# A change to a kernel

A Trainium2 kernel in raw Bass. Each change is traced through the code before it is run; then its result is given, and at the end why.

## The inputs

From the reference program:

~~~python
D_MODEL = 1024
BATCH = 1
SEQ = 512
DEPTH = 2
CHUNK = 64
HEAD_DIM = 64
ROPE_THETA = 10000.0
EPS = 1e-6
NEG = -1e30
SWA_WINDOW = 128
SWA_CHUNKS = SWA_WINDOW // CHUNK
SWA_Q_HEADS = 8
SWA_KV_HEADS = 2
SWA_GROUP = SWA_Q_HEADS // SWA_KV_HEADS
SWA_WIDTH = SWA_Q_HEADS * HEAD_DIM
SWA_KV_WIDTH = SWA_KV_HEADS * HEAD_DIM
SSM_WIDTH = 256
SSM_GROUP_CH = 16
SSM_GROUPS = SSM_WIDTH // SSM_GROUP_CH
SSM_STATE = 64
SSM_DT_MIN = 1e-3
SSM_DT_MAX = 1e-1
FOX_HEADS = 4
FOX_WIDTH = FOX_HEADS * HEAD_DIM
FOX_BLOCK = 128
MIX_WIDTH = SWA_WIDTH + SSM_WIDTH + FOX_WIDTH
D_FF = 2816
IN_SIZES = (SWA_WIDTH, SWA_KV_WIDTH, SWA_KV_WIDTH, SSM_WIDTH, FOX_WIDTH, FOX_WIDTH, FOX_WIDTH, FOX_HEADS)
IN_WIDTH = sum(IN_SIZES)
IN_SPLITS = tuple(int(s) for s in np.cumsum(IN_SIZES)[:-1])
MIX_SPLITS = (SWA_WIDTH, SWA_WIDTH + SSM_WIDTH)
kernel_name = "hymba_swa_s5_fox_macaron_trunk"
~~~

The reference program's inputs, by name, type and shape:

~~~text
x: float32 [1, 512, 1024]
norm_gains: float32 [2, 6, 1024]
ffn1_gate: float32 [2, 1024, 2816]
ffn1_up: float32 [2, 1024, 2816]
ffn1_down: float32 [2, 2816, 1024]
w_in: float32 [2, 1024, 1796]
swa_sinks: float32 [2, 8]
ssm_lambda_re: float32 [2, 16, 64]
ssm_lambda_im: float32 [2, 16, 64]
ssm_log_dt: float32 [2, 16]
ssm_b_re: float32 [2, 16, 64, 16]
ssm_b_im: float32 [2, 16, 64, 16]
ssm_c_re: float32 [2, 16, 16, 64]
ssm_c_im: float32 [2, 16, 16, 64]
ssm_d: float32 [2, 256]
ssm_glu_w: float32 [2, 256, 256]
ssm_glu_b: float32 [2, 256]
fox_f_bias: float32 [2, 4]
mix_norm_gain: float32 [2, 1024]
w_out: float32 [2, 1024, 1024]
ffn2_gate: float32 [2, 1024, 2816]
ffn2_up: float32 [2, 1024, 2816]
ffn2_down: float32 [2, 2816, 1024]
~~~

## The kernel

This version passes the check below. Parts that the changes do not touch are left out, as marked.

~~~python
from contextlib import ExitStack
import numpy as np
import concourse.bass as bass
from concourse import mybir
F32 = mybir.dt.float32
F32R = mybir.dt.float32r
BF16 = mybir.dt.bfloat16
I32 = mybir.dt.int32
ALU = mybir.AluOpType
ACT = mybir.ActivationFunctionType
AX = mybir.AxisListType
P = 128
SEQ = 512
# ... lines 14 to 17 left out
KD = D_MODEL // P
KF = D_FF // P
# ... lines 20 to 33 left out
NCH = SEQ // CL
# ... lines 35 to 43 left out
RAW_SLOTS, SPLIT_SLOTS = 4, 2
N_GU, N_DOWN, N_IN, N_OUT = 2 * KF, 2 * KD, 16, KD
U_GU1 = 0
U_DOWN1 = U_GU1 + N_GU
U_IN = U_DOWN1 + N_DOWN
U_OUT = U_IN + N_IN
U_GU2 = U_OUT + N_OUT
U_DOWN2 = U_GU2 + N_GU
U_LAYER = U_DOWN2 + N_DOWN
# ... lines 53 to 55 left out
X_SIG, X_QA, X_ROT = 2, 3, 4
assert all(u % RAW_SLOTS == 0 for u in (U_DOWN1, U_IN, U_OUT, U_GU2, U_DOWN2, U_LAYER))
# ... lines 58 to 61 left out
N_COLS = len(COLS)
N_AHEAD = TILE["vc0"]
IN_BANK0 = (0, 6, 8)
IN_BANK1 = (1, 7) + tuple(range(N_AHEAD, N_COLS))
CUM0 = 96
ITEMS = [("swa", j, None, i, list(range(max(0, i - 1), i + 1))) for j in range(SWA_PAIRS) for i in range(TOK)]
ITEMS += [("fox", h // 2, h, i, list(range(i + 1))) for h in range(FOX_HEADS) for i in range(TOK)]
N_ITEMS = len(ITEMS)
N_PAIRS = SWA_PAIRS + FOX_PAIRS
def units_of(m):
    return (m, 1) if m < TILE["fc"] else (m, 2) if m == TILE["fc"] else (m + 1, 1)
def bank_of(m):
    if m in IN_BANK0:
        return 0, IN_BANK0.index(m)
    if m in IN_BANK1:
        return 1, IN_BANK1.index(m)
    return {2: 2, 3: 3, 4: 5, 5: 6}[m], None
def gu_slot(u):
    return (0, X_SIG, 1, X_QA)[u] if u < 4 else u % 2
def in_slot(u):
    return (0, X_SIG, X_QA, X_QA, 1)[u] if u < 5 else (u + 1) % 2
# ... lines 83 to 89 stand in the diff
    pi = s % 3
    half = pi == 1 and i in (2, 3)
    slot = in_slot(i) if pi == 1 else gu_slot(i)
    since = ((2, 4, 3, 4, 5, 5, 2) if pi == 1 else (2, 4, 3, 4, 4, 3))[i]
    return (s // 3) * U_LAYER + STAGE_UNIT[pi] + i, slot, KD // 2 * (half and i == 3), KD // 2 if half and i == 2 else KD, since
def third(s):
    return (2, 3) if s % 3 == 1 else (2,)
def fourth(s):
    return 4 if s % 3 == 1 else 3
def last_item(pr):
    return (pr + 1) * TOK if pr < SWA_PAIRS else SWA_PAIRS * TOK + (pr - SWA_PAIRS + 1) * 2 * TOK
K_ID, K_CAUSAL, K_SWA, K_COS, K_SIN = 0, 128, 256, 512, 1024
K_ALL = 1536
R_GAIN, R_MIX, R_GLUB = 0, 96, 112
R_A = 116
# ... lines 105 to 121 left out
def build(nc, x, norm_gains, ffn1_gate, ffn1_up, ffn1_down, w_in, swa_sinks, lam_re, lam_im, log_dt,
# ... lines 123 to 129 left out
    with ExitStack() as ctx:
        def sb(name, shape, dt=F32):
            return ctx.enter_context(nc.sbuf_tensor(name, shape, dt))
        def sem(name):
            return ctx.enter_context(nc.semaphore(name))
        hT = sb("hT", [P, KD, SEQ])
        xl = sb("xl", [P, KD, SEQ], F32R)
        with ExitStack() as alias:
            yF = alias.enter_context(nc.sbuf_tensor("yF", [P, KD, SEQ], F32))
        xh = sb("xh", [P, KD, SEQ], F32R)
        raw = sb("raw", [P, RAW_SLOTS, KH, P])
        wh = sb("wh", [P, SPLIT_SLOTS, KH, P], F32R)
# ... lines 142 to 165 left out
        with ExitStack() as inside:
            Hh = inside.enter_context(nc.sbuf_tensor("Hh", [P, KF, SEQ], F32R))
            Hl = inside.enter_context(nc.sbuf_tensor("Hl", [P, KF, SEQ], F32R))
        with ExitStack() as setup:
            def at(name, shape):
                return setup.enter_context(nc.sbuf_tensor(name, shape, F32))
# ... lines 172 to 195 left out
        with ExitStack() as alias:
            yM = alias.enter_context(nc.sbuf_tensor("yM", [P, KD, SEQ], F32))
        kz = sb("kz", [P, 4, SEQ])
        with ExitStack() as alias:
            cmat = alias.enter_context(nc.sbuf_tensor("cmat", [P, 2, ST, P], F32))
# ... lines 201 to 207 left out
        yB = sb("yB", [P, 2, SEQ])
        sb("tmat_rest", [P, 2, SEQ])
        with ExitStack() as alias:
            whr = alias.enter_context(nc.sbuf_tensor("whr", [P, KD, P], F32R))
            wlr = alias.enter_context(nc.sbuf_tensor("wlr", [P, KD, P], F32R))
        rot = sb("rot", [P, 4, SEQ])
        gst = sb("gst", [P, 2, SEQ])
        hst = sb("hst", [P, 2, SEQ])
        u8 = sb("u8", [P, GROUPS, NCH])
        prob = sb("prob", [P, PROBS, SEQ])
        probT = sb("probT", [P, 2, SEQ])
        gluw = sb("gluw", [P, 2, 2 * P])
        branch_r = [hst[:, 0, :], hst[:, 1, :], gst[:, 0, :]]
        ps = [ctx.enter_context(nc.psum_tensor(f"ps{b}", [P, SEQ], F32)) for b in range(8)]
# ... lines 222 to 228 stand in the diff
        w_hi = sem("weight_hi_ready")
        w_split = sem("weight_split_ready")
        unit_done = sem("unit_multiplied")
        gu_free = sem("gate_up_banks_free")
        si_v = sem("silu_step_by_vector")
        si_a = sem("silu_step_by_scalar")
        h_full = sem("ffn_inside_ready")
        h_hi = sem("ffn_inside_hi_ready")
        h_lo = sem("ffn_inside_split_ready")
        sq_rdy = sem("square_of_output_ready")
        yv = sem("gained_output_ready")
        yn = sem("normed_output_ready")
        y_used = sem("output_bank_used")
        post_sum = sem("post_norm_sum_ready")
# ... lines 243 to 253 left out
        x_hi = sem("input_tile_hi_ready")
        x_rdy = sem("input_tile_split_ready")
# ... lines 256 to 289 left out
        proj_free = [sem(f"projection_bank{i}_free") for i in range(2)]
# ... lines 291 to 310 left out
        s_exp = sem("score_exp_ready")
# ... lines 312 to 322 left out
        br_r = sem("branch_rstd_ready")
# ... lines 324 to 329 left out
        def w_high(slot, k0, k1):
            return wh[:, slot, k0:k1, :] if slot < SPLIT_SLOTS else (whx, whq, whr)[slot - SPLIT_SLOTS][:, k0:k1, :]
        def w_low(slot, k0, k1):
            return wl[:, slot, k0:k1, :] if slot < SPLIT_SLOTS else (wlx, wlq, wlr)[slot - SPLIT_SLOTS][:, k0:k1, :]
        def w_tile(high, slot, k):
            return (w_high if high else w_low)(slot, k, k + 1).rearrange("p a n -> p (a n)")
        @block.sync
        def _(sp):
# ... lines 338 to 350 left out
            def load(n, slot, dst, src):
                sp.wait_ge(w_split, n + 1)
                sp.sem_inc(sp_gate, 1)
                sp.dma_start(dst, src).then_inc(landed[slot], 16)
            def columns(w, l, c0):
                return w[bass.ds(l, 1), :, c0].rearrange("a (k p) f -> p (a k) f", p=P)
            def ffn_loads(l, base_gu, base_down, gate, up, down):
                with sp.Fori(0, KF // 2) as j:
                    for i in range(4):
                        load(l * U_LAYER + j * 4 + base_gu + i, i, raw[:, i, 0:KD, :],
                             columns((gate, up)[i % 2], l, bass.ds(j * (2 * P) + (i // 2) * P, P)))
                with sp.Fori(0, KD // 2) as j:
                    for i in range(4):
                        rows = slice((i % 2) * KH * P, (i % 2 + 1) * KH * P)
                        load(l * U_LAYER + j * 4 + base_down + i, i, raw[:, i, :, :],
                             down[bass.ds(l, 1), rows, bass.ds(j * (2 * P) + (i // 2) * P, P)]
                             .rearrange("a (k p) f -> p (a k) f", p=P))
            def mixer_params(l):
                sp.wait_ge(y_used, l * (3 * KD) + KD + 2)
                sp.dma_start(view2(cosr[:, :, :]), const[:, K_COS:K_ALL]).then_inc(m_load, 16)
                sp.dma_start(gluw[:, :, :], glu_w[bass.ds(l, 1)].rearrange("a (k p) n -> p (a k) n", p=P)).then_inc(m_load, 16)
            for l in range(DEPTH):
                ffn_loads(l, U_GU1, U_DOWN1, ffn1_gate, ffn1_up, ffn1_down)
                for m, (_, c0) in enumerate(COLS):
# ... lines 375 to 378 left out
                    for h in range(nu):
                        u = u0 + h
                        load(l * U_LAYER + U_IN + u, u % 4, raw[:, u % 4, 0:nk, :],
                             w_in[bass.ds(l, 1), h * nk * P:(h + 1) * nk * P, c0:c0 + P]
                             .rearrange("a (k p) f -> p (a k) f", p=P))
                with sp.Fori(0, N_OUT // 4) as j:
                    for i in range(4):
                        load(l * U_LAYER + j * 4 + U_OUT + i, i, raw[:, i, 0:KD, :],
# ... lines 387 to 394 left out
        def _(pe):
            pe.sem_inc(unit_done, SPLIT_SLOTS)
            pe.wait_ge(s_in, 16 * 8)
            pe.wait_ge(s_in2, 16)
            for k in range(KD):
                if k == 7:
                    pe.wait_ge(h_new, 1)
                for t in range(TOK):
                    mm = pe.transpose(ps[1 + k % 7][:, t * P:(t + 1) * P],
                                      yF[:, 2 * t + k // 4, (k % 4) * P:(k % 4 + 1) * P], ident[:, :])
                mm.then_inc(s_xt, 1)
                if k == 0:
                    pe.wait_ge(s_set, 1)
                    pe.transpose(ps[0][:, 0:R_A], sig[0:R_A, 0, 0:P], ident[0:R_A, 0:R_A]).then_inc(s_set2, 1)
                    pe.transpose(ps[0][:, P:P + R_B], sig[0:R_B, 1, 0:P], ident[0:R_B, 0:R_B]).then_inc(s_set2, 1)
            def three(bank, slot, kw, kx, first, last):
                pe.matmul(bank, w_tile(True, slot, kw), xh[:, kx, :], start=first, stop=False)
                pe.matmul(bank, w_tile(True, slot, kw), xl[:, kx, :], start=False, stop=False)
                return pe.matmul(bank, w_tile(False, slot, kw), xh[:, kx, :], start=False, stop=last)
            def unit_x(n, slot, bank, k0=0, nk=KD):
                pe.wait_ge(w_split, n + RAW_SLOTS + 1)
# ... lines 416 to 436 stand in the diff
                    if step == len(FIRST) - 2:
                        pre_norm(s)
                    for u in us_:
                        if u not in seen:
                            seen.add(u)
                            pe.wait_ge(w_split, cols[u][0] + RAW_SLOTS + 1)
                    for k in ks:
                        pe.wait_ge(x_hi, xn * KD + k + 1)
                        for u in us_:
                            bank = ps[u][:, :]
                            pe.matmul(bank, w_tile(True, cols[u][1], k), xh[:, k, :], start=(k == 0), stop=False)
                            pe.matmul(bank, w_tile(False, cols[u][1], k), xh[:, k, :], start=False, stop=False)
                        pe.wait_ge(x_rdy, xn * KD + k + 1)
                        for u in us_:
                            mm = pe.matmul(ps[u][:, :], w_tile(True, cols[u][1], k), xl[:, k, :], start=False, stop=(k == KD - 1))
                            if k == KD - 1:
                                mm.then_inc(unit_done, cols[u][2])
# ... lines 454 to 456 left out
            def post_norm(dn):
                pe.wait_ge(y_used, dn + KD + 1)
# ... lines 459 to 461 left out
            def ssm_matrix(l, step):
                if step >= 2:
                    pe.wait_ge(z_ev, l * STEPS + step - 1)
                bank = ps[SET_BANK[step % 2]]
                if step == 0:
                    pe.wait_ge(z_bc, (l + 1) * (16 * 9))
                    for ri in range(2):
                        for T in range(2):
                            mm = pe.transpose(bank[:, (ri * 2 + T) * P:(ri * 2 + T + 1) * P], cnat[:, ri, T, :], ident[:, :])
                elif step <= 4:
                    pe.wait_ge(z_vd, l * 12 + 6)
                    ri, th = (step - 1) // 2, (step - 1) % 2
                    for t in range(4):
                        mm = pe.transpose(bank[:, t * P:(t + 1) * P],
                                          bbd[:, ri, th * 4 + t, :, :].rearrange("p i c -> p (i c)"), ident[:, :])
                else:
                    pe.wait_ge(z_ev, l * STEPS + step)
                    for t in range(ST):
                        for ri in range(2):
                            for h in range(2):
                                r = slice(64 * h, 64 * h + 64)
                                mm = pe.matmul(ps[SET_BANK[h]][:, t * 16:t * 16 + 16],
                                               bbd[r, ri, t, :, :].rearrange("p i c -> p (i c)"),
                                               cT[r, ri, t, :], start=(ri == 0), stop=(ri == 1), skip_group_check=True)
                                if t == ST - 1 and ri == 1 and h == 0:
                                    mm.then_inc(g_mm, 1)
                mm.then_inc(z_mm, 1)
            def ffn(l, base_gu, base_down, f_ffn, d_base):
                pi = 2 * f_ffn
                tiles = l * (2 * KF) + f_ffn * KF
                n0 = l * U_LAYER + base_gu
                pe.wait_ge(gu_free, tiles + 2)
                first_four([(n0 + i, gu_slot(i), 1) for i in range(4)], l * 4 + STAGE_X[pi], l * 3 + pi)
                for u in range(4, 8):
                    if u == 6:
                        pe.wait_ge(pre_r, l * 3 + pi + 1)
                    unit_x(n0 + u, gu_slot(u), ps[2 * gu_pair(u // 2) + u % 2][:, :])
                def four(j, step_of, first=False):
                    for i in range(4):
                        if i % 2 == 0:
                            pe.wait_ge(gu_free, tiles + 3 + i // 2 if first else j * 2 + (tiles + i // 2 + 1))
                        unit_x(j * 4 + (n0 + i), gu_slot(4 + i), ps[2 * (i // 2) + i % 2][:, :])
# ... lines 504 to 515 left out
                def down_pair(j, peeled):
                    for i in range(4):
                        n = j * 4 + (l * U_LAYER + base_down + i)
                        if i % 2 == 0:
                            pe.wait_ge(y_used, j * 2 + (l * (3 * KD) + d_base + i // 2 + 1))
                        pe.wait_ge(w_split, n + RAW_SLOTS + 1)
                        if peeled and i < 2:
                            pe.wait_ge(h_lo, l * (2 * KF) + f_ffn * KF + (i + 1) * KH)
                        bank = ps[DOWN[i // 2]][:, :]
                        slot = down_slot(i)
                        for k in range(KH):
                            f = (i % 2) * KH + k
                            pe.matmul(bank, wh[:, slot, k, :], Hh[:, f, :], start=(f == 0), stop=False)
                            pe.matmul(bank, wh[:, slot, k, :], Hl[:, f, :], start=False, stop=False)
                            mm = pe.matmul(bank, wl[:, slot, k, :], Hh[:, f, :], start=False, stop=(f == KF - 1))
                        mm.then_inc(unit_done, 1)
# ... lines 532 to 535 left out
            def mixer(l):
                base = l * U_LAYER + U_IN
                def bank_free(m):
                    b, place = bank_of(m)
                    if place is not None:
                        pe.wait_ge(proj_free[b], l * len((IN_BANK0, IN_BANK1)[b]) + place + 1)
                def project(m):
# ... lines 543 to 545 left out
                    for h in range(nu):
                        unit_x(base + u0 + h, in_slot(u0 + h), ps[b][:, :], h * (KD // nu), KD // nu)
                def project_half(m, half):
                    b, place = bank_of(m)
                    u = units_of(m)[0]
                    if half == 0:
                        bank_free(m)
                        pe.wait_ge(w_split, base + u + RAW_SLOTS + 1)
                    for k in range(half * (KD // 2), (half + 1) * (KD // 2)):
                        mm = three(ps[b][:, :], in_slot(u), k, k, k == 0, k == KD - 1)
                    if half:
                        mm.then_inc(unit_done, 1)
                def values(v):
                    pe.wait_ge(vt_rdy, l * 3 + v + 1)
                    if v:
                        pe.wait_ge(pt_rdy, l * N_ITEMS + VALUES_AT[v] - LAG_T + 1)
                    for t in range(TOK):
                        mm = pe.transpose(ps[PT_BANK][:, t * P:(t + 1) * P], vT[:, t * P:(t + 1) * P], ident[:, :])
                    mm.then_inc(vt_mm, 1)
                def ssm_in():
# ... lines 566 to 568 left out
                    for t in range(ST):
                        for h in range(2):
                            for ri in range(2):
                                mm = pe.matmul(ps[BU_BANK[ri]][64 * h:64 * h + 64, t * NCH:(t + 1) * NCH],
                                               vmat[:, ri, t, 64 * h:64 * h + 64], u8[:, 2 * t + h, :],
                                               start=True, stop=True, skip_group_check=True)
                    mm.then_inc(bu_mm, 1)
# ... lines 576 to 585 left out
                def ssm_out():
                    pe.wait_ge(hs_rdy, l + 1)
                    for t in range(ST):
                        for ri in range(2):
                            for h in range(2):
                                r = slice(64 * h, 64 * h + 64)
                                mm = pe.matmul(ps[Y_BANK[h]][:, t * NCH + 1:(t + 1) * NCH], cmat[r, ri, t, :],
                                               hst[r, ri, t * NCH:(t + 1) * NCH - 1],
                                               start=False, stop=(ri == 1), skip_group_check=True)
                                if t == ST - 1 and ri == 1:
                                    mm.then_inc(sy_mm if h else o_mm, 1)
                def scores(n):
                    kind, j, h, i, keys = ITEMS[n]
                    g = l * N_ITEMS + n
                    if n >= 2:
                        pe.wait_ge(s_exp, g - 1)
                    bank = ps[S_BANK[n % 2]]
                    k0, nk = keys[0] * P, len(keys) * P
                    if kind == "swa":
                        if i == 0:
                            pe.wait_ge(qk_rdy, l * (1 + SWA_PAIRS) + 2 + j)
                        for a in range(2):
                            o = bank[:, a * 2 * P:a * 2 * P + nk]
                            pe.matmul(o, qa[:, j, i * P:(i + 1) * P], kz[:, 2 * (j // 2) + a, k0:k0 + nk],
                                      start=True, stop=False, skip_group_check=True)
                            mm = pe.matmul(o, identb[:, :], maskb[:, 3 * P - nk:3 * P],
                                           start=False, stop=True, skip_group_check=True)
                    else:
# ... lines 614 to 616 left out
                        pe.matmul(bank[:, 0:nk], qf[0:HD + 2, h, i * P:(i + 1) * P], kf[0:HD + 2, h, k0:k0 + nk],
                                  start=True, stop=False, skip_group_check=True)
                        mm = pe.matmul(bank[:, nk - P:nk], identb[:, :], maskb[:, 0:P],
                                       start=False, stop=True, skip_group_check=True)
                    mm.then_inc(s_mm, 1)
                def turn(n):
                    kind, j, h, i, keys = ITEMS[n]
                    g = l * N_ITEMS + n
# ... lines 625 to 631 left out
                    for a in range(2 if kind == "swa" else 1):
                        for b in range(len(keys)):
                            mm = pe.transpose(ps[PT_BANK][:, c * P:(c + 1) * P],
                                              prob[:, n % PROBS, a * 2 * P + b * P:a * 2 * P + (b + 1) * P], ident[:, :])
                            c += 1
                    mm.then_inc(pt_mm, 1)
                def attend(n):
                    kind, j, h, i, keys = ITEMS[n]
                    g = l * N_ITEMS + n
                    pe.wait_ge(pt_rdy, g + 1)
                    pr = j if kind == "swa" else SWA_PAIRS + j
                    if n == 0:
                        pe.wait_ge(proj_free[0], (l + 1) * len(IN_BANK0) + 1)
# ... lines 645 to 647 left out
                    for a in (range(2) if kind == "swa" else [h % 2]):
                        for b, kt in enumerate(keys):
# ... lines 650 to 653 left out
                            mm = pe.matmul(ps[PV_BANK][64 * a:64 * a + 64, i * P:(i + 1) * P], v,
# ... lines 655 to 657 left out
                    mm.then_inc(pv_mm, 1)
                def branch_sum(b):
                    pe.wait_ge(b_add, l * 4 + (3, 4)[b])
                    if b == 0:
                        pe.wait_ge(bu_free, l + 1)
                    else:
                        pe.wait_ge(gl_lg, l * 2 + 1)
                    pe.matmul(ps[BRANCH[b][0]][:, :], ones[:, :], acc[:, :], start=True, stop=True).then_inc(b_mm, 1)
                def fox_sum(d):
                    pe.wait_ge(b_sq, l * KD + d + 1)
                    pe.matmul(ps[BRANCH[2][0]][:, :], ones[:, :], sq[:, d % 2, :], start=(d == 6), stop=(d == 7)).then_inc(b_mm, 1)
                def glu():
                    pe.wait_ge(y_ld, (l + 1) * 16)
                    for m in range(2):
                        for k in range(2):
# ... lines 673 to 678 stand in the diff
                           l * 4 + STAGE_X[1], l * 3 + 1)
                for m in range(4, N_AHEAD):
                    project(m)
                    if m == SSM_IN_AHEAD:
                        ssm_in()
                    if m == TILE["va"] + 2:
                        values(0)
                for s in range(N_ITEMS + LAG_PV):
                    if s == SSM_OUT_AT - 2:
                        ssm_direct()
                    if s == SSM_OUT_AT:
                        ssm_out()
                    if s < N_ITEMS:
                        scores(s)
                    if s in PROJECT_AT:
                        project_half(PROJECT_AT[s], 0)
                    if s - 1 in PROJECT_AT:
                        project_half(PROJECT_AT[s - 1], 1)
                    if LAG_T <= s < N_ITEMS + LAG_T:
                        turn(s - LAG_T)
                    if s >= LAG_PV:
                        attend(s - LAG_PV)
                    if s in VALUES_AT:
# ... lines 702 to 723 stand in the diff
                mixer(l)
                ffn(l, U_GU2, U_DOWN2, 1, 2 * KD)
            for half in range(2):
                pe.wait_ge(h_new, KD + DEPTH * 3 * KD - (4 if half == 0 else 0))
                for t in range(TOK):
                    for k in range(4):
                        mm = pe.transpose(ps[2 * t + half][:, k * P:(k + 1) * P],
                                          hT[:, 4 * half + k, t * P:(t + 1) * P], ident[:, :])
                    mm.then_inc(s_row, 1)
        @block.scalar
        def _(act):
            for k in range(KD):
                act.wait_ge(s_xt, k + 1)
                act.activation(hT[:, k, :], ps[1 + k % 7][:, :], ACT.Copy).then_inc(h_new, 1)
            act.activation(maskb[:, :], full[:, 0, 0:K_COS - K_CAUSAL], ACT.Copy).then_inc(act_c, 1)
# ... lines 739 to 749 left out
            def split(n, q, slot4, slot, nk, occupant=2, k0=0):
                act.wait_ge(landed[slot4], q * 16 + 16)
                act.wait_ge(unit_done, n + SPLIT_SLOTS + 1 - occupant)
                act.activation(w_high(slot, k0, nk), raw[:, slot4, 0:nk - k0, :], ACT.Copy).then_inc(w_hi, 1)
            def split_unit(n, slot, nk=KD, occupant=2, k0=0):
                split(n, n // 4, n % 4, slot, nk, occupant, k0)
            def split_ahead(s, i):
                n, slot, k0, k1, since = ahead(s, i)
                split_unit(n, slot, k1, since, k0)
# ... lines 759 to 770 left out
            def pre_norm(s):
                l, pi = s // 3, s % 3
                for d in range(KD):
                    act.wait_ge(h_new, s * KD + d + 1)
                    act.activation(xh[:, d, :], hT[:, d, :], ACT.Copy,
                                   scale=prm[:, bass.ds(l * 48 + STAGE_GAIN[pi] * KD + d, 1)]).then_inc(x_hi, 1)
# ... lines 777 to 784 left out
            def square_out(dn, last_unit, bank):
                act.wait_ge(unit_done, last_unit + SPLIT_SLOTS + 1)
                act.wait_ge(y_used, dn + 1)
                act.activation(sq[:, bank % 2, :], ps[bank][:, :], ACT.Square).then_inc(sq_rdy, 1)
            def ssm_matrix(l, step):
                act.wait_ge(z_mm, l * STEPS + step + 1)
                bank = ps[SET_BANK[step % 2]]
                if step == 0:
                    for ri in range(2):
                        for h in range(2):
                            r = slice(64 * h, 64 * h + 64)
                            src = bank[r, ri * 2 * P:(ri + 1) * 2 * P].rearrange("p (t g c) -> p t g c", g=2, c=16)
                            last = act.activation(cT[r, ri, :, :], src[:, :, h, :], ACT.Copy, scale=-1.0 if ri else 1.0)
                            last.then_inc(z_ev if ri and h else act_c, 1)
                elif step <= 4:
# ... lines 800 to 803 left out
                    act.activation(evict[:, step % 2, :], bank[:, :], ACT.Copy).then_inc(z_ev, 1)
# ... lines 805 to 810 left out
            def ffn(l, base_gu, base_down, f_ffn, d_base):
# ... lines 812 to 825 left out
                n0 = l * U_LAYER + base_gu
                for f in range(4):
                    if f >= 2:
                        split_unit(n0 + 6 + f, gu_slot(6 + f))
                    sigmoid(tiles + f)
                    if f < 2:
                        split_unit(n0 + 6 + f, gu_slot(6 + f))
                    if f == 0:
                        act.wait_ge(unit_done, n0 + 3 + SPLIT_SLOTS + 1)
                    high(tiles + f, f % 2, bass.ds(f, 1))
                def four(j, step_of, i0=0, free=None):
                    for i in range(i0, 4):
# ... lines 838 to 856 left out
                def down_pair(j, peeled):
                    for i in range(4):
                        n = j * 4 + (l * U_LAYER + base_down + i)
                        split(n, j + (l * U_LAYER + base_down) // 4, i, down_slot(i), KH)
# ... lines 861 to 863 left out
                        if i % 2 == 1 and not (peeled and i == 1):
                            square_out(j * 2 + (l * (3 * KD) + d_base + i // 2 - 1), n - 2, DOWN[1 - i // 2])
# ... lines 866 to 872 left out
                square_out(l * (3 * KD) + d_base + KD - 1, l * U_LAYER + base_down + N_DOWN - 1, DOWN[1])
            def mixer(l):
                base = l * U_LAYER + U_IN
                def swap(m, r):
                    act.wait_ge(unit_done, base + units_of(m)[0] + SPLIT_SLOTS + 1)
# ... lines 878 to 896 left out
                for u in range(5, N_AHEAD + 3):
                    if u > 6:
                        split_unit(base + u, in_slot(u))
# ... lines 900 to 907 left out
                def exps(n):
                    kind, j, h, i, keys = ITEMS[n]
                    act.wait_ge(s_max, l * N_ITEMS + n + 1)
                    nk = len(keys) * P
                    b = n % PROBS
                    if kind == "swa":
# ... lines 914 to 918 left out
                        for a in range(2):
                            act.activation(stat[:, b, 4 + a:5 + a],
                                           sinks[:, bass.ds(l, 1), 2 * j + a:2 * j + a + 1].rearrange("p a h -> p (a h)"),
                                           ACT.Exp, bias=stat[:, b, a:a + 1]).then_inc(s_exp if a else act_c, 1)
                    else:
                        act.activation(prob[:, b, 0:nk], ps[S_BANK[n % 2]][:, 0:nk], ACT.Exp,
                                       bias=stat[:, b, 0:1], accum_out=stat[:, b, 2:3]).then_inc(s_exp, 1)
                def turned(n):
                    kind, j, h, i, keys = ITEMS[n]
                    g = l * N_ITEMS + n
# ... lines 929 to 933 left out
                def pair_out(pr):
                    act.wait_ge(pv_mm, l * N_ITEMS + last_item(pr))
# ... lines 936 to 956 left out
                def branch_root(b):
                    bank, _, _, width = BRANCH[b]
# ... lines 959 to 962 left out
                    root(ps[bank][:, :], width, branch_r[b], br_ln, l * 3 + b + 1, br_r)
                def x_high(d):
                    act.wait_ge(x_full, l * KD + d + 1)
                    act.activation(xh[:, d, :], full[:, d % 2, :], ACT.Copy).then_inc(x_hi, 1)
                for s in range(N_ITEMS + LAG_PV):
                    if LAG_T <= s < N_ITEMS + LAG_T:
                        turned(s - LAG_T)
                    if s < N_ITEMS:
# ... lines 971 to 976 left out
                    if s - 2 in PROJECT_AT and PROJECT_AT[s - 2] + 2 < N_COLS:
                        u = units_of(PROJECT_AT[s - 2] + 2)[0]
                        split_unit(base + u, in_slot(u))
# ... lines 980 to 985 left out
                                           ACT.Copy).then_inc(y0_rdy, 1)
                    if s in SQUARE_AT:
                        square(SQUARE_AT[s])
                    if s - 1 in GELU_AT:
                        T = GELU_AT.index(s - 1)
                        act.wait_ge(gl_v, l * 6 + 2 * T + 1)
                        sigmoid_of(sig[:, 1, :], 2.0 * GELU_C, l * 12 + 3 * T)
                    if s in (20, 21):
                        m = s - 20
                        act.wait_ge(gl_lg, l * 2 + m + 1)
                        sigmoid_of(gst[:, m, :], 1.0, l * 12 + 6 + 3 * m)
                    if s == 22:
                        branch_root(0)
                    if s == 27:
# ... lines 1000 to 1026 stand in the diff
            for l in range(DEPTH):
                pre_norm(l * 3)
                ffn(l, U_GU1, U_DOWN1, 0, 0)
                post_norm(l * 3)
                pre_norm(l * 3 + 1)
                mixer(l)
                post_norm(l * 3 + 1)
                pre_norm(l * 3 + 2)
                ffn(l, U_GU2, U_DOWN2, 1, 2 * KD)
                post_norm(l * 3 + 2)
            for half in range(2):
                for t in range(TOK):
                    act.wait_ge(s_row, half * TOK + t + 1)
                    if half == 0 and t == 0:
                        act.wait_ge(h_new, KD + DEPTH * 3 * KD)
                    act.activation(yF[:, 2 * t + half, :], ps[2 * t + half][:, :], ACT.Copy).then_inc(s_rowc, 1)
        @block.vector
        def _(dve):
# ... lines 1045 to 1050 left out
            dve.sem_inc(w_split, RAW_SLOTS)
            dve.sem_inc(gu_free, 2)
            dve.sem_inc(y_used, 2)
            dve.sem_inc(proj_free[0], 1)
            dve.sem_inc(proj_free[1], 1)
# ... lines 1056 to 1110 left out
            def low(n, slot4, slot, nk, k0=0):
                dve.wait_ge(w_hi, n + 1)
                V.tensor_tensor(w_low(slot, k0, nk), raw[:, slot4, 0:nk - k0, :],
                                w_high(slot, k0, nk).bitcast(F32), ALU.subtract).then_inc(w_split, 1)
            def low_unit(n, slot, nk=KD, k0=0):
                low(n, n % 4, slot, nk, k0)
            def low_ahead(s, i):
                n, slot, k0, k1, _ = ahead(s, i)
                low_unit(n, slot, k1, k0)
            def x_low(s, d):
                l, pi = s // 3, s % 3
                dve.wait_ge(x_hi, (l * 4 + STAGE_X[pi]) * KD + d + 1)
                V.scalar_tensor_tensor(xl[:, d, :], hT[:, d, :], prm[:, bass.ds(l * 48 + STAGE_GAIN[pi] * KD + d, 1)],
                                       xh[:, d, :].bitcast(F32), ALU.mult, ALU.subtract).then_inc(x_rdy, 1)
# ... lines 1125 to 1132 left out
            def out_last(l, dn, y, d, half, bank, which):
                dve.wait_ge(sq_rdy, dn + 1)
                V.tensor_scalar(y, ps[bank][:, :], prm[:, bass.ds(l * 48 + which * KD + d, 1)], half,
                                ALU.mult, ALU.mult).then_inc(yv, 1)
                dve.wait_ge(yv, dn + 1)
                dve.sem_inc(y_used, 1)
            def out_tile(l, dn, y, d, half, bank, which, first):
                dve.wait_ge(sq_rdy, dn + 1)
                V.tensor_scalar(y, ps[bank][:, :], prm[:, bass.ds(l * 48 + which * KD + d, 1)], half,
                                ALU.mult, ALU.mult).then_inc(yv, 1)
                if first:
                    V.tensor_copy(acc[:, :], sq[:, bank % 2, :]).then_inc(y_used, 1)
                else:
                    dve.wait_ge(y_used, dn + 2)
                    V.tensor_tensor(acc[:, :], acc[:, :], sq[:, bank % 2, :], ALU.add).then_inc(y_used, 1)
# ... lines 1148 to 1163 left out
            def ffn(l, base_gu, base_down, f_ffn, d_base, post_gain):
# ... lines 1165 to 1174 left out
                def times_up(fn, fb, b, n_up):
                    dve.wait_ge(unit_done, n_up + SPLIT_SLOTS + 1)
# ... lines 1177 to 1185 left out
                n0 = l * U_LAYER + base_gu
# ... lines 1187 to 1189 left out
                dve.wait_ge(unit_done, n0 + 1 + SPLIT_SLOTS + 1)
                dve.wait_ge(pre_r, s + 1)
                for f in range(4):
                    fn = tiles + f
                    dve.wait_ge(unit_done, n0 + 2 * f + SPLIT_SLOTS + 1)
                    if f >= 2:
                        low_unit(n0 + 6 + f, gu_slot(6 + f))
                    silu(fn, gu_pair(f), (lambda: low_h(fn - 1, (f - 1) % 2, bass.ds(f - 1, 1))) if f else (lambda: low_ahead(s, 5)))
                    if f < 2:
                        low_unit(n0 + 6 + f, gu_slot(6 + f))
                    times_up(fn, f % 2, gu_pair(f), n0 + 2 * f + 1)
                def powers_step(k):
# ... lines 1202 to 1211 left out
                    step = (lambda: V.tensor_tensor(a, c_i, p_i, ALU.mult), lambda: V.tensor_tensor(b, c_i, p_r, ALU.mult),
# ... lines 1213 to 1216 left out
                def four(j, i0=0, set_up=False):
                    for i in range(i0, 4):
# ... lines 1219 to 1223 left out
                        if i % 2 == 0:
                            dve.wait_ge(unit_done, n - 2 + SPLIT_SLOTS + 1)
# ... lines 1226 to 1238 left out
                def down_pair(j, peeled):
                    for i in range(4):
                        n = j * 4 + (l * U_LAYER + base_down + i)
                        low(n, i, down_slot(i), KH)
                        if peeled and i == 0:
                            dve.wait_ge(unit_done, l * U_LAYER + base_gu + N_GU - 2 + SPLIT_SLOTS + 1)
                            silu(fn, gu_pair(KF - 1), lambda: low_h(fn - 1, 0, bass.ds(KF - 2, 1)))
                            times_up(fn, 1, gu_pair(KF - 1), l * U_LAYER + base_gu + N_GU - 1)
                            low_h(fn, 1, bass.ds(KF - 1, 1))
                        if i % 2 == 1 and not (peeled and i == 1):
                            d = j * 2 + (i // 2 - 1)
                            out_tile(l, d + (l * (3 * KD) + d_base),
                                     yF[:, bass.ds(d, 1), :].rearrange("p a n -> p (a n)"), d, 0.5,
                                     DOWN[1 - i // 2], post_gain, peeled)
# ... lines 1253 to 1259 left out
                out_last(l, l * (3 * KD) + d_base + KD - 1, yF[:, KD - 1, :], KD - 1, 0.5, DOWN[1], post_gain)
            def mixer(l):
                base = l * U_LAYER + U_IN
                mlink = link
                def complete(m):
                    u0, nu = units_of(m)
                    dve.wait_ge(unit_done, base + u0 + nu - 1 + SPLIT_SLOTS + 1)
                def free(m, done=None, count=0):
                    if bank_of(m)[1] is not None:
                        if done is not None:
                            dve.wait_ge(done, count)
                        dve.sem_inc(proj_free[bank_of(m)[0]], 1)
# ... lines 1272 to 1337 left out
                def maxes(n):
# ... lines 1339 to 1341 left out
                    dve.wait_ge(s_mm, l * N_ITEMS + n + 1)
# ... lines 1343 to 1352 left out
                def norms(n):
# ... lines 1354 to 1356 left out
                    dve.wait_ge(s_exp, l * N_ITEMS + n + 1)
# ... lines 1358 to 1369 left out
                def x_tile(d):
                    b = 0 if d < 4 else 1 if d < 6 else 2
                    src = qa[:, d, :] if d < 4 else yB[:, d - 4, :] if d < 6 else qf[:, 2 * (d - 6), :]
                    dve.wait_ge(br_r, l * 3 + b + 1)
                    if d >= 2:
                        dve.wait_ge(x_rdy, (l * 4 + 2) * KD + d - 1)
                    V.scalar_tensor_tensor(full[:, d % 2, :], src, prm[:, bass.ds(R_MIX + l * 8 + d, 1)],
                                           branch_r[b], ALU.mult, ALU.mult).then_inc(x_full, 1)
                def x_tile_low(d):
                    dve.wait_ge(x_hi, (l * 4 + 2) * KD + d + 1)
                    V.tensor_tensor(xl[:, d, :], full[:, d % 2, :], xh[:, d, :].bitcast(F32),
                                    ALU.subtract).then_inc(x_rdy, 1)
# ... lines 1382 to 1391 left out
                for u in range(5, N_AHEAD + 3):
                    if u > 6:
                        low_unit(base + u, in_slot(u))
# ... lines 1395 to 1414 left out
                for s_ in range(N_ITEMS + LAG_N):
                    if s_ < N_ITEMS:
                        maxes(s_)
                    if s_ >= LAG_N:
                        norms(s_ - LAG_N)
                    if s_ - 2 in PROJECT_AT:
                        m = PROJECT_AT[s_ - 2]
# ... lines 1422 to 1425 left out
                        if m + 2 < N_COLS:
                            u = units_of(m + 2)[0]
                            low_unit(base + u, in_slot(u))
                    if s_ in GELU_AT:
                        T = GELU_AT.index(s_)
# ... lines 1431 to 1436 left out
                    if s_ - 2 in GELU_AT:
                        T = GELU_AT.index(s_ - 2)
# ... lines 1439 to 1441 left out
                    if s_ == 20:
# ... lines 1443 to 1447 left out
                    if s_ in (21, 22):
                        m = s_ - 21
                        dve.wait_ge(gl_a, l * 12 + 9 + 3 * m)
                        V.tensor_tensor(yB[:, m, :].rearrange("p (c j) -> p j c", j=CL),
                                        us[:, m, :].rearrange("p (j c) -> p j c", j=CL),
                                        gst[:, m, :].rearrange("p (j c) -> p j c", j=CL), ALU.mult).then_inc(gl_v, 1)
                    if s_ in ADD_AT:
                        d = ADD_AT[s_]
                        dve.wait_ge(b_sq, l * KD + d + 1)
                        if d in (1, 5):
                            if d == 5:
                                dve.wait_ge(b_mm, l * 4 + 1)
                            V.tensor_tensor(acc[:, :], sq[:, 0, :], sq[:, 1, :], ALU.add).then_inc(b_add, 1)
                        else:
                            dve.wait_ge(b_add, l * 4 + d - 1)
                            V.tensor_tensor(acc[:, :], acc[:, :], sq[:, d % 2, :], ALU.add).then_inc(b_add, 1)
                    if s_ in XLO_AT:
# ... lines 1465 to 1490 stand in the diff
                x_low(0, d)
            for l in range(DEPTH):
                ffn(l, U_GU1, U_DOWN1, 0, 0, 1)
                post_norm(l * 3, lambda d: yF[:, d, :])
                mixer(l)
                post_norm(l * 3 + 1, lambda d: yM[:, d, :])
                ffn(l, U_GU2, U_DOWN2, 1, 2 * KD, 5)
                post_norm(l * 3 + 2, lambda d: yF[:, d, :])
        @block.gpsimd
        def _(pool):
            G = nc.gpsimd
            def await_(semaphore, value):
                pool.wait_ge(semaphore, value)
                pool.sem_inc(pool_gate, 1)
# ... lines 1505 to 1536 left out
            def ssm_setup(l):
                lt = slice(l * ST, (l + 1) * ST)
                if l:
                    await_(unit_done, l * U_LAYER + SPLIT_SLOTS)
# ... lines 1541 to 1607 left out
            for l in range(DEPTH):
                ssm_setup(l)
                await_(y_used, l * (3 * KD) + KD + 2)
# ... lines 1611 to 1632 left out
                settle(G.tensor_tensor(hst[:, 1, :], hst[:, 1, :], im_c, ALU.add))
                pool.sem_inc(hs_rdy, 1)
                await_(o_mm, l + 1)
                await_(sy_mm, l + 1)
                G.memset(kf[HD:HD + 2, :, :], 1.0)
                settle(G.memset(qf[HD:HD + 2, :, :], 1.0))
                await_(cum_rdy, l + 1)
                for h in range(FOX_HEADS):
                    r = P - FOX_HEADS + h
                    pool.dma_start(qf[HD:HD + 1, h, :], full[r:r + 1, 0, :]).then_inc(aug_ld, 16)
                    pool.dma_start(kf[HD + 1:HD + 2, h, :], full[r:r + 1, 1, :]).then_inc(aug_ld, 16)
                await_(gl_v, l * 6 + 4)
                by_chunk = mix_y[l].rearrange("m (g h) (j c) -> h (m g) j c", g=8, j=CL)
                for j in range(CL):
                    pool.dma_start(by_chunk[:, :, j, :], u8[16 * j:16 * j + 16, :, :]).then_inc(y_st, 16)
# ... lines 1648 to 1653 stand in the diff
GELU_AT = (6, 9)
PROJECT_AT = {0: 9, 4: 10, 8: 11, 12: 12, 16: 13, 19: 14}
VALUES_AT = (None, 8, 20)
SSM_IN_AHEAD, TURN_AHEAD, SSM_OUT_AT = 7, 10, 4
XHI_AT = {23: 0, 24: 1, 25: 2, 26: 3, 28: 4, 29: 5}
XLO_AT = {24: 0, 25: 1, 26: 2, 27: 3, 29: 4, 30: 5}
_INS = ["x", "norm_gains", "ffn1_gate", "ffn1_up", "ffn1_down", "w_in", "swa_sinks", "ssm_lambda_re",
        "ssm_lambda_im", "ssm_log_dt", "ssm_b_re", "ssm_b_im", "ssm_c_re", "ssm_c_im", "ssm_d", "ssm_glu_w",
        "ssm_glu_b", "fox_f_bias", "mix_norm_gain", "w_out", "ffn2_gate", "ffn2_up", "ffn2_down"]
def kernel(**inputs):
    import concourse.bacc as bacc
    from concourse.bass_utils import run_bass_kernel_spmd
    nc = bacc.Bacc("TRN2", target_bir_lowering=False, num_devices=1)
    arrays, args = {}, []
    for name in _INS:
# ... lines 1669 to 1677 left out
~~~

## The check

Each version is built for the chip and then run in the instruction-level simulator with its race detector on. The run must end, and the outputs must be finite and agree with the reference within bounds. A version can fail by a data race, a semaphore race, a deadlock, NaN or inf, wrong values, a read of memory that it has not written, or a refusal by the build. The simulator fills memory that was never written with NaN and refuses most reads of bytes that still belong to an earlier tile.

## Change 1, to the kernel above

~~~diff
--- before.py
+++ after.py
@@ -83,7 +83,9 @@
 def down_slot(i):
     return i % 2
 def out_slot(i):
-    return (1, 0, X_ROT)[i] if i < 3 else i % 2
+    return (1, 0, X_ROT, X_QA)[i] if i < 4 else (i + 1) % 2
+def out_bank(d):
+    return (6, 1, 2, 3, 4, 5, 2, 3)[d]
 def gu_pair(f):
     return f if f < 4 else f % 2
 def ahead(s, i):
@@ -222,7 +224,7 @@
         S_BANK, PT_BANK, PV_BANK, Y_BANK = (2, 3), 4, 0, (5, 7)
         SET_BANK = (4, 5)
         BU_BANK, POST_BANK, PRE_BANK = (6, 7), 6, 7
-        DOWN, OUT = (4, 5), (2, 3)
+        DOWN = (4, 5)
         GLU_BANK = (5, 7)
         BRANCH = ((6, 0, 3, 4 * P), (5, 4, 5, 2 * P), (7, 6, 7, 2 * P))
         landed = [sem(f"weight_landed{i}") for i in range(RAW_SLOTS)]
@@ -416,21 +418,6 @@
                 for k in range(nk):
                     mm = three(bank, slot, k, k0 + k, k0 + k == 0, k0 + k == KD - 1)
                 mm.then_inc(unit_done, 1)
-            def first_two(n, banks, xn, ks, slots):
-                for k in ks:
-                    pe.wait_ge(x_hi, xn * KD + k + 1)
-                    if k == 0:
-                        pe.wait_ge(w_split, n + 1 + RAW_SLOTS + 1)
-                    for i in range(2):
-                        bank = ps[banks[i]][:, :]
-                        pe.matmul(bank, w_tile(True, slots[i], k), xh[:, k, :], start=(k == 0), stop=False)
-                        pe.matmul(bank, w_tile(False, slots[i], k), xh[:, k, :], start=False, stop=False)
-                    pe.wait_ge(x_rdy, xn * KD + k + 1)
-                    for i in range(2):
-                        mm = pe.matmul(ps[banks[i]][:, :], w_tile(True, slots[i], k), xl[:, k, :], start=False,
-                                       stop=(k == KD - 1))
-                        if k == KD - 1:
-                            mm.then_inc(unit_done, 1)
             def first_four(cols, xn, s):
                 seen = set()
                 for step, (ks, us_) in enumerate(FIRST):
@@ -673,6 +660,21 @@
                             mm = pe.matmul(ps[GLU_BANK[m]][:, :], gluw[:, k, m * P:(m + 1) * P], us[:, k, :],
                                            start=(k == 0), stop=(k == 1))
                         mm.then_inc(gl_mm, 1)
+                def out_part(d0, ks):
+                    n = l * U_LAYER + U_OUT + d0
+                    for k in ks:
+                        if k == 0:
+                            pe.wait_ge(w_split, n + 1 + RAW_SLOTS + 1)
+                            if d0 == 0:
+                                pe.wait_ge(proj_free[1], (l + 1) * len(IN_BANK1) + 1)
+                                pe.wait_ge(br_r, l * 3 + 1)
+                            else:
+                                pe.wait_ge(s_exp, (l + 1) * N_ITEMS)
+                        pe.wait_ge(x_rdy, (l * 4 + 2) * KD + k + 1)
+                        for d in (d0, d0 + 1):
+                            mm = three(ps[out_bank(d)][:, :], out_slot(d), k, k, k == 0, k == KD - 1)
+                            if k == KD - 1:
+                                mm.then_inc(unit_done, 1)
                 for m in range(2):
                     bank_free(m)
                 first_four([(base, in_slot(0), 1), (base + 1, in_slot(1), 1), (base + 3, in_slot(2), 2), (base + 4, in_slot(4), 1)],
@@ -702,22 +704,21 @@
                         values(VALUES_AT.index(s))
                     if s in SUM_AT:
                         branch_sum(SUM_AT[s])
+                    if s in OUT_AT:
+                        out_part(0, OUT_AT[s])
                     if s == 29:
                         fox_sum(6)
                     if s == 19:
                         glu()
-                n = l * U_LAYER + U_OUT
-                pe.wait_ge(y_used, l * (3 * KD) + KD + 2)
-                slots = [out_slot(i) for i in range(2)]
-                first_two(n, OUT, l * 4 + 2, range(0, 3), slots)
+                out_part(2, range(0, 3))
                 fox_sum(7)
-                first_two(n, OUT, l * 4 + 2, range(3, KD), slots)
-                def out_four(j, i0, slot):
-                    for i in range(i0, 4):
-                        pe.wait_ge(y_used, l * (3 * KD) + KD + j * 4 + i + 1)
-                        unit_x(l * U_LAYER + j * 4 + U_OUT + i, slot(i), ps[OUT[i % 2]][:, :])
-                out_four(0, 2, out_slot)
-                out_four(1, 0, lambda i: out_slot(4 + i))
+                out_part(2, range(3, 6))
+                out_part(0, range(6, KD))
+                out_part(2, range(6, KD))
+                for d in range(4, KD):
+                    if d >= 6:
+                        pe.wait_ge(y_used, l * (3 * KD) + KD + d - 1)
+                    unit_x(l * U_LAYER + U_OUT + d, out_slot(d), ps[out_bank(d)][:, :])
                 post_norm(l * (3 * KD) + KD)
             for l in range(DEPTH):
                 ffn(l, U_GU1, U_DOWN1, 0, 0)
@@ -1000,27 +1001,21 @@
                         branch_root(1)
                     if s in XHI_AT:
                         x_high(XHI_AT[s])
-                    if s == 30:
-                        for i in range(3):
-                            split_unit(l * U_LAYER + U_OUT + i, out_slot(i), KD, 4 if i == 2 else 2)
+                    if s in OUT_SPLIT_AT:
+                        i = OUT_SPLIT_AT[s]
+                        split_unit(l * U_LAYER + U_OUT + i, out_slot(i), KD, (2, 2, 4, 5)[i])
                 square(7)
                 branch_root(2)
                 x_high(6)
                 x_high(7)
-                def out_four(j, i0):
-                    for i in range(i0, 4):
-                        n = l * U_LAYER + j * 4 + U_OUT + i
-                        if j or i != 2:
-                            split_unit(n, out_slot(4 * j + i), KD, 3 if j == 0 else 2)
-                        square_out(l * (3 * KD) + KD + j * 4 + i - 2, n - 2, OUT[i % 2])
-                out_four(0, 2)
-                for j in range(1, N_OUT // 4):
-                    out_four(j, 0)
-                for i in (2, 3):
-                    if i == 3:
+                n = l * U_LAYER + U_OUT
+                for d in range(KD):
+                    for i in SPLIT_BEHIND.get(d, ()):
+                        split_unit(n + i, out_slot(i), KD, 4 if i < 6 else 2)
+                    if d == 7:
                         split_ahead(l * 3 + 2, 0)
                         split_ahead(l * 3 + 2, 1)
-                    square_out(l * (3 * KD) + KD + 4 + i, l * U_LAYER + U_OUT + 4 + i, OUT[i % 2])
+                    square_out(l * (3 * KD) + KD + d, n + d, out_bank(d))
             act.wait_ge(prm_rdy, 1)
             for i in range(4):
                 split_ahead(0, i)
@@ -1465,26 +1460,20 @@
                         x_tile_low(XLO_AT[s_])
                     if s_ in XHI_AT:
                         x_tile(XHI_AT[s_])
-                    if s_ == 31:
-                        for i in range(3):
-                            low_unit(l * U_LAYER + U_OUT + i, out_slot(i))
+                    if s_ - 1 in OUT_SPLIT_AT:
+                        i = OUT_SPLIT_AT[s_ - 1]
+                        low_unit(l * U_LAYER + U_OUT + i, out_slot(i))
                 x_tile(6)
                 x_tile(7)
                 x_tile_low(6)
                 x_tile_low(7)
-                def out_four(j, i0):
-                    for i in range(i0, 4):
-                        if j or i != 2:
-                            low_unit(l * U_LAYER + j * 4 + U_OUT + i, out_slot(4 * j + i))
-                        d = j * 4 + i - 2
-                        out_tile(l, l * (3 * KD) + KD + d, yM[:, d, :], d, 1.0, OUT[i % 2], 3, d == 0)
-                out_four(0, 2)
-                for j in range(1, N_OUT // 4):
-                    out_four(j, 0)
-                out_tile(l, l * (3 * KD) + KD + 6, yM[:, 6, :], 6, 1.0, OUT[0], 3, False)
+                for d in range(KD - 1):
+                    for i in SPLIT_BEHIND.get(d, ()):
+                        low_unit(l * U_LAYER + U_OUT + i, out_slot(i))
+                    out_tile(l, l * (3 * KD) + KD + d, yM[:, d, :], d, 1.0, out_bank(d), 3, d == 0)
                 low_ahead(l * 3 + 2, 0)
                 low_ahead(l * 3 + 2, 1)
-                out_last(l, l * (3 * KD) + KD + 7, yM[:, 7, :], 7, 1.0, OUT[1], 3)
+                out_last(l, l * (3 * KD) + KD + 7, yM[:, 7, :], 7, 1.0, out_bank(7), 3)
             for i in range(4):
                 low_ahead(0, i)
             for d in range(KD):
@@ -1648,6 +1637,9 @@
                 await_(y_st, (l + 1) * (16 * CL))
                 pool.dma_start(us[:, :, :], mix_y[l].rearrange("m p n -> p m n")).then_inc(y_ld, 16)
 EXP_LN_SET = 6
+SPLIT_BEHIND = {0: (4, 5), 4: (6,), 5: (7,)}
+OUT_SPLIT_AT = {21: 0, 22: 1, 30: 2, 31: 3}
+OUT_AT = {26: (0,), 27: (1,), 28: (2,), 29: (3,), 31: (4,), 32: (5,)}
 SQUARE_AT = {12: 0, 13: 1, 16: 2, 20: 3, 22: 4, 23: 5, 28: 6}
 SUM_AT = {21: 0, 24: 1}
 ADD_AT = {14: 1, 17: 2, 21: 3, 24: 5}
~~~

### Trace

1. The diff, hunk by hunk.
 - `out_slot`: unit 3 moves to `X_QA`; units 4..7 become `(i + 1) % 2`. New `out_bank` gives 6,1,2,3,4,5,2,3.
 - `OUT` removed from the bank constants.
 - PE: `first_two` removed with its waits on `x_hi`, `w_split`, `x_rdy`.
 - PE: `out_part` added, with waits on `w_split`, `proj_free[1]`, `br_r`, `s_exp`, `x_rdy`; writes banks 6,1 or 2,3; increments `unit_done`.
 - PE loop: `OUT_AT` calls, then a new tail. The `y_used` waits ahead of units 0..5 go; units 6 and 7 keep one.
 - ACT: splits of units 0..3 move to s = 21, 22, 30, 31; later splits follow `SPLIT_BEHIND`.
 - DVE: matching `low_unit` calls and `out_tile` with `out_bank`.
 - Tables `SPLIT_BEHIND`, `OUT_SPLIT_AT`, `OUT_AT`.

2. Slot map. Old: 0→1, 1→0, 2→4, 3→1, 4→0, 5→1, 6→0, 7→1. New: 0→1, 1→0, 2→4, 3→3, 4→1, 5→0, 6→1, 7→0. The last two output units have swapped slots, so every user of slots 0 and 1 after the mixer needs a check (step 8).

3. Banks 6 and 1 at s = 26. Does anything still use them? Bank 6 last holds `branch_sum(0)` (s = 21), read by `branch_root(0)`, which signals `br_r`; PE waits `pe.wait_ge(br_r, l * 3 + 1)`. Bank 1 holds projections; the wait on `proj_free[1]` at `(l + 1) * len(IN_BANK1) + 1` is the initial 1 plus every free of this layer. Between s = 26 and the tail PE writes banks 2, 3 (scores), 4 (turns), 0 (attend) and 7 (fox_sum). No start flag clears the two open groups, since the Trainium skill's PSUM page limits clearing to the bank written.

4. Banks 2 to 5.
 - Banks 2, 3: `s_exp` at `(l + 1) * N_ITEMS`, with N_ITEMS = 16 + 16 = 32, means every exp has read its scores; each followed `s_max`.
 - Bank 4: the last `attend` waited `pt_rdy` for its own turn, and PE reaches unit 4 later.
 - Bank 5: `branch_root(1)` reads it. PE has waited `x_rdy` of tile 7, and `x_tile(4)` earlier on DVE waited `br_r` for branch 1. Ordered.
 - Reuse: with dn = l*24 + 8, tile t brings `y_used` to dn + t + 3. Unit 6 waits dn + 5, tile 2, bank 2; unit 7 waits dn + 6, tile 3, bank 3. Both match.

5. `sq[:, bank % 2, :]`: banks 6,1,2,3,4,5,2,3 alternate parity, so `y_used` at dn + d + 1 (tile d - 2) still guards the slot. `fox_sum(7)` reads `sq` slot 1; tile 1's square waits `unit_done` of unit 1, issued on PE after that sum, and matmuls complete in order by the TensorE page. Tile 7 ends in parity 1, as before.

6. Progress. PE at s = 26 needs `x_rdy` of tile 0 from DVE step 24 and `w_split` of units 0, 1 from DVE steps 22, 23. At s = 31 and 32 it needs tiles 4 and 5, from DVE steps 29 and 30, whose scores PE issued earlier. Tiles 6, 7 need `branch_root(2)`, which needs `fox_sum(7)`, placed before any k = 6. Units 4, 5 are split after units 0, 1 finish, before unit 4 runs. Unit 3's low half falls on DVE step 32, which exists if LAG_N is at least 1; that constant is left out. No cycle appears.

7. Splits inside the mixer. `split` waits `unit_done` at n + 3 - occupant, so unit n - occupant has finished.
 - Unit 0, occupant 2: in unit 14, slot (14+1)%2 = 1, matches slot 1. Unit 1: in unit 15, slot 0, matches.
 - Unit 4, occupant 4: unit 0, slot 1. Unit 5: unit 1, slot 0. Unit 6, occupant 2: unit 4, slot 1. Unit 7: unit 5, slot 0. All match.
 - Unit 3 in `X_QA`: the placement of `whq` is left out; its name suggests the bytes of `qa`. If so, `x_tile(3)` reads `qa[:, 3, :]` at step 26, and ACT's `x_high(3)` waited `x_full` for it before the split at s = 31. DVE writes the low half after its own `x_tile(3)`, having waited `w_hi` from that split. Covered.

8. The first units of the second FFN. At d == 7 ACT runs `split_ahead(l * 3 + 2, 0)` before `square_out` of tile 7. In `ahead`, `pi` = 2, slot = `gu_slot(0)` = 0, since = `(2, 4, 3, 4, 4, 3)[0]` = 2. `STAGE_UNIT` is left out, but stage 2 is the `U_GU2` FFN, whose `first_four` uses n0 = l * U_LAYER + `U_GU2`; N_OUT = 8 puts n at output unit 8. The wait is then `unit_done` ≥ n + 2 + 1 - 2 = n + 1. With the initial 2, that means n - 1 units done: output units 0..6.
 Who holds slot 0 then? In the old map unit 6 did, so since = 2 was exact. In the new map unit 7 does, since `(7 + 1) % 2` = 0, and unit 6 is in slot 1. Nothing in the diff changes `gu_slot` or `ahead`.

9. Does another wait cover unit 7?
 - `landed[0]`: the load of unit 8 waits `w_split` at n + 1, meaning unit 4 was split. It says nothing of unit 7's matmuls.
 - `square_out` of tile 6, just before on ACT, waits `unit_done` for unit 6 only, and `y_used` dn + 7, tile 4.
 - The wait for unit 7 stands in `square_out(…, n + 7, …)`, after the two `split_ahead` calls.
 So when unit 6 ends, ACT squares 512 columns and copies into `wh[:, 0]`, while PE runs unit 7: 8 k-steps of three matmuls, all reading `wh[:, 0, k]` or `wl[:, 0, k]`. Unit 7's own waits (`y_used` tile 3, `w_split` unit 7) are normally met early, so the accesses overlap in time.

10. The low half: `low_ahead(l * 3 + 2, 0)` waits only `w_hi` at n + 1, then writes `wl[:, 0]`. DVE's preceding `out_tile` of tile 6 waits `sq_rdy` of tile 6, again unit 6 only. Its `low_ahead` comes before `out_last`, where unit 7 would be implied. This is a second unordered write against the same matmuls.

11. The other early units: unit 1 uses `X_SIG`, not touched here. Unit 2, slot 1, since 3, waits for output unit 7, later than the new holder, unit 6. Unit 3 in `X_QA`, since 4, waits for output unit 7 too (11 - 4), later than output unit 3. Only slot 0 is exposed.

12. Weighing. Banks, counts and progress hold on the printed lines. The swapped slots leave the write of `wh[:, 0]` and `wl[:, 0]` ordered only behind unit 6, while unit 7 reads them in both layers. The Trainium skill's overview states that engines are unsynchronized without semaphores, so this is an unordered write against a read. The race detector should report it in layer 0, before wrong numbers could be compared. The forecast is a data race.

Verdict before the run: it fails with a data race (chance of passing: 4 in 100).

### Result

The version failed with a data race.

~~~text
RaceCondition: Single-core race (core 0)
WRITE(wh) without proper synchronization with prior op READ(wh) which is DVE instruction #556, but this WRITE is only synchronized with DVE instructions through #555.
Prior Instruction I-10687 : DVE TensorTensor wait:S[weight_hi_ready]>=84 out=[dt.float32r@wl_set:[[2816, 128], [1, 1024]]] in=[dt.float32@raw_set+4224:[[5632, 128], [1, 1024]], dt.float32@wh_set:[[2816, 128], [1, 1024]]] op=AluOpType.subtract  update:S[weight_split_ready]++1
Current Instruction I-8003 : ACT Activation wait:S[unit_multiplied]>=85 out=[dt.float32r@wh_set:[[2816, 128], [1, 1024]]] in=[dt.float32@raw_set:[[5632, 128], [1, 1024]], 0, 1, 0] func=ActivationFunctionType.Copy  update:S[weight_hi_ready]++1
~~~

## Trying a fix

Steps 8 to 10 found it. In the message, `weight_hi_ready` 84 is output unit 7's low half (76 + 7 + 1), reading `wh` slot 0; `unit_multiplied` 85 is unit 84's wait, counting only through unit 82. DVE's read is named instead of PE's. The second FFN's first entry needs `since` 1.

~~~diff
--- before.py
+++ after.py
@@ -93,5 +93,5 @@
     half = pi == 1 and i in (2, 3)
     slot = in_slot(i) if pi == 1 else gu_slot(i)
-    since = ((2, 4, 3, 4, 5, 5, 2) if pi == 1 else (2, 4, 3, 4, 4, 3))[i]
+    since = ((2, 4, 3, 4, 5, 5, 2) if pi == 1 else (2 - pi // 2, 4, 3, 4, 4, 3))[i]
     return (s // 3) * U_LAYER + STAGE_UNIT[pi] + i, slot, KD // 2 * (half and i == 3), KD // 2 if half and i == 2 else KD, since
 def third(s):
~~~

Unit 84 then waits for 86, so output unit 7 has finished; PE had waited for its low half, which orders both readers of slot 0. Unit 7 needs only tile 3 and its own split, both earlier on ACT and DVE, so no cycle forms. Stages 0 and 1 keep their values. The main remaining risk is a hidden fault later, for instance around `X_QA`, whose placement is left out. Chance of passing: 90 in 100.

The patched version passed the check.

The pass confirms that unit 84's wait was one unit short. It settles nothing beyond the check; the patched version was not run on a chip. The patch cures the fault and keeps the slot map of the change. It gives up the overlap of output unit 7's matmuls with ACT's copy of unit 84, and with the copy of unit 85 queued behind it. Units 86 and 87 already waited for output unit 7.

## Why change 1 failed

The rule, from the code: `split` releases a slot once unit `n - occupant` has been multiplied, so that number must name the last holder of the bytes that the copy writes in the slot, or a later unit, unless another wait already puts the copy after that holder. Before the change, `i % 2` kept output unit 6 as the last holder of slot 0, and since 2 named it exactly.

A chip could compute wrong values (not run): the overview calls engines unsynchronized, and nothing keeps ACT's copy off the slot while unit 7's matmuls read it.

The trace in hindsight. Step 8 decided it: its wait of n + 1 and its unguarded holder, output unit 7, are what the message shows. Step 9 followed the matmuls as the reader of slot 0. The message names an earlier reader, DVE's low half of the same unit, exposed by the same missing order; step 9's "`y_used` dn + 7, tile 4" is the limit that the message appears to show, since DVE runs that low half soon after tile 4.

The result settles step 8's doubt over `STAGE_UNIT`. Step 10's second write, to `wl[:, 0]`, shares the cause; in the patched version it is ordered, since it follows ACT's copy, which now follows output unit 7. Step 6 rested on `LAG_N` and step 7 on the placement of `whq`, both left out; the patched version keeps the same `OUT_SPLIT_AT` and unit 3 in `X_QA`, and its pass bears out both conclusions, though it does not show where `whq` lies.

To carry over. When a change renumbers which slot a unit uses, recompute every hard-coded "how many units back" wait for those slots, including those of the next stage that the diff does not touch.
